# A change to a kernel

A Trainium2 kernel in raw Bass. Each change is traced through the code before it is run; then its result is given, and at the end why.

## The inputs

From the reference program:

~~~python
D_MODEL = 1024
BATCH = 1
SEQ = 512
DEPTH = 1
HEAD_DIM = 64
ROPE_THETA = 10000.0
RMS_EPS = 1e-6
NEG_INF = -1e30
Q_BLOCK = 64
A_HEADS = 8
IDX_HEADS = 8
IDX_DIM = 32
DSA_TOPK_MAX = 256
B_HEADS = 8
B_KV_HEADS = 2
B_GROUP = B_HEADS // B_KV_HEADS
CMP_LEN = 32
CMP_STRIDE = 16
CMP_HIDDEN = 128
SLC_LEN = 64
SLC_TOPN = 16
WINDOW = 512
N_GROUPS = 4
EXPERTS_PER_GROUP = 8
N_EXPERTS = N_GROUPS * EXPERTS_PER_GROUP
TOP_K_INNER = 2
D_EXPERT = 256
MOE_BLOCK = 256
IN_SPLITS = (A_HEADS * HEAD_DIM, HEAD_DIM, HEAD_DIM, IDX_HEADS * IDX_DIM, IDX_DIM, IDX_HEADS,
             B_HEADS * HEAD_DIM, 6 * B_KV_HEADS * HEAD_DIM, 3 * B_HEADS, D_MODEL, D_MODEL)
IN_WIDTH = sum(IN_SPLITS)
SPLIT_POINTS = tuple(int(v) for v in np.cumsum(IN_SPLITS)[:-1])
N_HEADS = 8
QK_NOPE_DIM = 128
QK_ROPE_DIM = 64
V_HEAD_DIM = 128
Q_LORA_RANK = 3 * D_MODEL // 8
KV_LORA_RANK = D_MODEL // 4
Q_BLOCK_2 = 128
CONV_CHANNELS = D_MODEL
CONV_WIDTH = 31
D_FF = 4 * D_MODEL
N_BRANCHES = 2
def setup_inputs(seed=0):
    out = dict(first_inputs(seed))
    for name, value in second_inputs(seed + 1).items():
        if name != "x":
            out[name + "_2"] = value
    for name, value in third_inputs(seed + 2).items():
        if name != "x":
            out[name + "_3"] = value
    return out
def setup_inputs(seed=0):
    import zlib
    import numpy as np
    out = dict(_drawn_inputs(seed))
    spreads = {}
    factors = {'b_group': 8.0, 'fox_bf_3': 4.84}
    for name, (base, spread) in spreads.items():
        noise = np.random.default_rng([zlib.crc32(name.encode()), seed]).standard_normal(out[name].shape)
        drawn = base * np.exp(spread * noise) if base else spread * noise
        out[name] = jnp.asarray(drawn.astype(out[name].dtype))
    for name, factor in factors.items():
        out[name] = (out[name] * factor).astype(out[name].dtype)
    return out
~~~

## The kernel

This version passes the check below. Parts that the changes do not touch are left out, as marked.

~~~python
from collections import deque
from contextlib import ExitStack
import numpy as np
import concourse.bass as bass
from concourse import mybir
ALU = mybir.AluOpType
ACT = mybir.ActivationFunctionType
F32 = mybir.dt.float32
F32R = mybir.dt.float32r
U32 = mybir.dt.uint32
I32 = mybir.dt.int32
AX = mybir.AxisListType.X
P = 128
L = 512
D = 1024
NT = 4
# ... lines 17 to 89 left out
        self.go, self.own, self.ends, self.name = engine, own, ends, name
# ... lines 91 to 95 left out
    def inc(self, signal, key=None, by=1):
        signal.n += by
        if key is not None:
            assert signal.at.get(key, signal.n) == signal.n, key
            signal.at[key] = signal.n
        self.last = (signal.sem, signal.n)
        return signal.sem, by
# ... lines 103 to 106 left out
class Slab:
    def __init__(self, slot, pieces, before):
        self.slot, self.pieces, self.before, self.freed, self.also = slot, pieces, before, None, []
class Norm:
    def __init__(self, tag, K, n, acc, ring, root, bank):
        self.tag, self.K, self.n, self.acc, self.ring, self.root, self.bank = tag, K, n, acc, ring, root, bank
    def square(self, k):
        return self.acc if k == 0 else self.ring[(k - 1) % len(self.ring)]
def build(nc, a, out):
    with ExitStack() as ctx:
        V, A, T = nc.vector, nc.scalar, nc.tensor
        def sb(name, shape, dt=F32):
            return ctx.enter_context(nc.sbuf_tensor(name, shape, dt))
        def signal(name):
            s = Signal(ctx.enter_context(nc.semaphore(name)))
            signals.append(s)
            return s
        signals = []
        KB = 1024
        RBASE = (nc.sbuf_base + 31) // 32 * 32
        sb("region", [P, 42 * KB + 8])
        def at(name, off, shape, dt=F32):
            return nc.alloc_sbuf_tensor_at(name, shape, dt, offset=RBASE + off)
        NSLOT = 4
        slots = [at(f"w{i}", 16 * KB * i, [P, 4096]) for i in range(NSLOT)]
        slots += [at(f"w{4 + i}", o, [P, 2048]) for i, o in enumerate((0, 8 * KB, 80 * KB, 80 * KB + 38400))]
        slots += [at(f"w{8 + i}", o, [P, n]) for i, (o, n) in enumerate(
            ((0, 2304), (9216, 2304), (18 * KB, 1024), (22 * KB, 1024), (26 * KB, 1024)))]
        slots += [at("w13", 64 * KB, [P, 4096])]
        slots += [at(f"w{14 + i}", (116 + 8 * i) * KB, [P, 2048]) for i in range(5)]
        pair = [(at(f"ws{i}h", o * KB, [P, 1024], F32R), at(f"ws{i}l", (o + 4) * KB, [P, 1024], F32R))
                for i, o in enumerate((48, 56, 160))]
        ps = [ctx.enter_context(nc.psum_tensor(f"ps{i}", [P, 512], F32)) for i in range(8)]
# ... lines 140 to 153 left out
        class Room:
            def __init__(self, base, size):
                self.base, self.size, self.top = base, size, 0
            def __call__(self, *shape):
                n = int(np.prod(shape))
# ... lines 159 to 161 left out
                return v.rearrange("p (a b) -> p a b", b=shape[1]) if len(shape) == 2 else v
        mm, tp = signal("s_mm"), signal("s_tp")
        ev, hi, own_a = signal("s_ev"), signal("s_hi"), signal("s_act")
        dv, lo, own_v = signal("s_dv"), signal("s_lo"), signal("s_dve")
        pl = signal("s_pl")
        own_p, own_s, own_t = signal("s_pool"), signal("s_sp"), signal("s_pe")
        land = [signal(f"s_land{i}") for i in range(len(slots))]
        in_con, in_rest, in_x, in_pos = signal("s_con"), signal("s_rest"), [signal(f"s_x{j}") for j in range(4)], signal("s_pos")
        in_sw, in_z = signal("s_sw"), [signal("s_z0"), signal("s_z1")]
        in_l, out_row = signal("s_l"), [signal(f"s_row{i}") for i in range(NT)]
# ... lines 172 to 187 left out
        slabs, in_slot = [], {}
        def slab(slot, pieces):
            slabs.append(Slab(slot, pieces, in_slot.get(slot)))
            in_slot[slot] = len(slabs) - 1
            return len(slabs) - 1
        def columns(slot, w, cols, K=8):
            n = sum(m for _, m in cols)
            pieces, off = [], 0
            for c0, m in cols:
                pieces.append((slots[slot][:, 0:K * n].rearrange("p (k n) -> p k n", k=K)[:, :, off:off + m],
                               w[:, c0:c0 + m].rearrange("(k p) n -> p k n", p=P)))
                off += m
            s = slab(slot, pieces)
            return s, slots[slot][:, 0:K * n].rearrange("p (k n) -> p k n", k=K)
        def landed(s):
            return land[slabs[s].slot](s)
        tiles, in_pair, next_pair, low_on_pool = [], {}, [0], set()
        def tile(s, v, K, ring=(0, 1, 2)):
            b = ring[next_pair[0] % len(ring)]
            next_pair[0] += 1
            tiles.append((s, v, K, b, in_pair.get(b)))
            in_pair[b] = len(tiles) - 1
        def stream(slot, w, cols, K=8, ring=(0, 1, 2)):
            s, v = columns(slot, w, cols, K)
            first = len(tiles)
            for c in range(0, sum(m for _, m in cols), P):
                tile(s, v[:, :, c:min(c + P, v.shape[2])], K, ring)
# ... lines 215 to 229 stand in the diff
                t = e.tile
                if t in low_on_pool:
# ... lines 232 to 238 stand in the diff
            return e.go
        def pe_tile(e, t, bank, src, arrived=None):
            e.wait_ge(*lo(("lo", t)))
            p, K = pair_of(t), tiles[t][2]
            for k in range(K):
                high, low = (s[k] if isinstance(s, list) else s[:, k, :] for s in src[0:2])
# ... lines 245 to 248 left out
                i = e.go.matmul(bank, p[1][:, k, :], high, start=False, stop=k == K - 1)
            i.then_inc(*e.inc(mm, ("tile", t)))
        def products(e, bank, pairs, key):
            n = len(pairs)
            for j, (lt, rt) in enumerate(pairs):
                i = e.go.matmul(bank, lt, rt, start=j == 0, stop=j == n - 1)
            i.then_inc(*e.inc(mm, key))
# ... lines 256 to 259 left out
        def products_at(e, items, key):
            for dst, lt, rt in items:
# ... lines 262 to 265 left out
        def turns(e, items, key):
            for dst, src in items:
                k = src.shape[0]
# ... lines 269 to 279 left out
        def pe_sum(e, N):
            e.wait_ge(*dv((N.tag, "add", N.K - 1)))
            products_at(e, [(N.bank[:, i:i + 1], N.acc[:, P * i:P * i + P], ones[:, 0:1]) for i in range(NT)], (N.tag, "sum"))
        def pe_sum_most(e, N):
            e.wait_ge(*dv((N.tag, "add", N.K - 2)))
            for i in range(NT):
                e.go.matmul(N.bank[:, i:i + 1], N.acc[:, P * i:P * i + P], ones[:, 0:1], start=i == 0, stop=False, skip_group_check=True)
        def pe_sum_last(e, N):
            e.wait_ge(*ev((N.tag, "sq", N.K - 1)))
            s = N.square(N.K - 1)
            for i in range(NT):
                m = e.go.matmul(N.bank[:, i:i + 1], s[:, P * i:P * i + P], ones[:, 0:1], start=False, stop=True, skip_group_check=True)
            m.then_inc(*e.inc(mm, (N.tag, "sum")))
        def act_root(e, N):
            e.wait_ge(*mm((N.tag, "sum")))
            e.wait_ge(*dv("eps"))
            e.go.activation(N.root, N.bank[:, 0:NT], ACT.Sqrt, bias=eps, scale=1.0 / N.n).then_inc(*e.inc(ev, (N.tag, "root")))
# ... lines 297 to 299 left out
        def pe_spread(e, N):
            e.wait_ge(*dv((N.tag, "recip")))
            items = []
            for i in range(NT):
                c = N.root[:, i:i + 1]
                items.append((N.bank[:, P * i:P * i + P], bass.AP(tensor=c.tensor, offset=c.offset, ap=[c.ap[0], [0, P]]), ident))
            products_at(e, items, (N.tag, "row"))
        def pe_gram(e, N, k, src):
            for i in range(NT):
                s = src[:, P * i:P * i + P]
                m = e.go.matmul(N.bank[:, P * i:P * i + P], s, s, start=k == 0 and i == 0, stop=k == N.K - 1 and i == NT - 1)
            m.then_inc(*e.inc(mm, (N.tag, "gram", k)))
        def dve_diagonal(e, N):
            def four(v):
                return v.rearrange("p (i n) -> p i n", i=NT)
            e.wait_ge(*mm((N.tag, "gram", N.K - 1)))
            every = bass.AP(tensor=ident.tensor, offset=ident.offset, ap=[ident.ap[0], [0, NT], *ident.ap[1:]])
# ... lines 317 to 319 left out
        def act_root_of(e, N):
            e.wait_ge(*dv((N.tag, "sum")))
            e.go.activation(N.root, N.root, ACT.Sqrt, bias=eps, scale=1.0 / N.n).then_inc(*e.inc(ev, (N.tag, "root")))
        def dve_row(e, N):
            e.wait_ge(*mm((N.tag, "row")))
        TWO = 2 * np.pi
# ... lines 326 to 328 left out
        def dve_angles(e, tag, w, pos, ang, kk):
# ... lines 330 to 332 left out
            for j, shift in ((0, 0.25), (1, 0.0)):
# ... lines 334 to 344 left out
                if shift:
                    e.go.tensor_scalar(dst, dst, float(np.pi / 2), None, ALU.add).then_inc(*e.inc(own_v))
# ... lines 347 to 354 left out
        def angle_rest(e, tag, w, j, shift, ang, kk):
# ... lines 356 to 362 left out
            if shift:
                e.go.tensor_scalar(dst, dst, float(np.pi / 2), None, ALU.add).then_inc(*e.inc(own_v))
# ... lines 365 to 373 left out
        w1 = a["w_in"]
        room = Room(arena, ARENA)
        qa, ka, va = room(4, 512), room(512), room(4, 64)
        qi, ki = room(2, 512), room(512)
        gi = room(4, 32)
        qbn, qbr = room(4, 512), room(4, 512)
        kcr, vcr = room(512), room(512)
        ksl, kwi = room(512), room(512)
        vsl, vwi = room(4, 128), room(4, 128)
# ... lines 383 to 387 left out
        mx8 = room(8)
        hid = room(2, 64)
        small_w = room(256)
        pe_b = room(2, 32)
        HP_A = 96
        hpE = pair_at("hpa", 16)
# ... lines 394 to 438 stand in the diff
        def raw_of(g):
            m = g - G_Q
            return qbn[:, m, :] if first[g][5] == "both" else tm[nth[g] % 4][:]
        def p1_sp(e):
            for j in range(4):
                e.go.dma_start(x[:, 2 * j:2 * j + 2, :], a["xT"][256 * j:256 * j + 256, :].rearrange("(k p) n -> p k n", p=P)
# ... lines 445 to 447 left out
            load_slabs(e, sA[1] + 1)
            e.go.dma_start(con[:, 256:NCONST], a["consts"][:, 256:NCONST]).then_inc(*e.inc(in_rest, "con", 16))
            src = a["positions"]
            e.go.dma_start(posi1, bass.AP(tensor=src.tensor, offset=src.offset, ap=[[0, P], [1, 512]])
                           ).then_inc(*e.inc(in_pos, 1, 16))
        def p1_act(e):
            e.tile_end = split_t[NG - 5]
# ... lines 455 to 463 left out
            for g in range(NG):
                kind, dst, b = first[g][5], first[g][6], ps[g % 4]
                if kind in ("rope", "rope32"):
                    e.wait_ge(*dv(("roped", nth[g] - 4)))
                if kind in ("rope", "rope32", "both"):
                    dst = raw_of(g)
                e.wait_ge(*p1_done(g)[0](p1_done(g)[1]))
# ... lines 471 to 479 stand in the diff
                    e.go.activation(dst, b[:], ACT.Copy, scale=f).then_inc(*e.inc(own_a))
                    e.wait_ge(*dv(("sw", r - 3) if r >= 3 else ("h1", 7)))
                    for q in range(4):
                        to, of = 32 * q, 32 * (q ^ 1)
                        e.go.activation(ps[5 + r % 3][to:to + 32, :], b[of:of + 32, :], ACT.Copy, scale=f if q % 2 else -f
                                        ).then_inc(*e.inc(ev if q == 3 else own_a, ("p1", g) if q == 3 else None))
                else:
                    e.go.activation(dst, b[:, 0:n], ACT.Copy).then_inc(*e.inc(ev, ("p1", g)))
                act_hi(e, p1_ahead(g))
                if g == NG - 2:
                    e.tile_end = gate_t[0]
                    act_hi(e, gate_t[0])
                if g == 1:
                    act_sines(e, "a1", 0)
                if g == G_VC:
                    for which, (raw, gr) in enumerate(((kcr, G_KC), (vcr, G_VC))):
                        e.wait_ge(*ev(("p1", gr)))
                        for q in range(2):
                            e.go.dma_start(z2[which][0:64, q, :], raw[64 * q:64 * q + 64, :]).then_inc(*e.inc(in_z[which], None, 16))
# ... lines 499 to 513 stand in the diff
                dve_fold(e, n1, k)
            dve_recip(e, n1)
            dve_row(e, n1)
            e.wait_ge(*in_con("con"))
            for k in range(8):
                e.go.scalar_tensor_tensor(out=h[:, k, :], in0=x[:, k, :], scalar=vcol("norm_mix", k), in1=n1.bank[:],
                                          op0=ALU.mult, op1=ALU.mult).then_inc(*e.inc(dv, ("h1", k)))
# ... lines 521 to 531 left out
            def rope(g):
                r, dst = nth[g], first[g][6]
                narrow = first[g][5] == "rope32"
# ... lines 535 to 537 left out
                e.wait_ge(*(mm(("sw", r)) if narrow else ev(("p1", g))))
                e.go.tensor_tensor(s[:], ps[5 + r % 3][:], sin, ALU.mult).then_inc(*e.inc(dv, ("sw", r)))
                c = tm[r % 4][:]
                if first[g][5] == "both" and r >= 4:
# ... lines 542 to 545 left out
            for g in range(NG):
                if g + 1 < NG:
                    dve_lo(e, p1_ahead(g + 1))
                if g in nth:
                    rope(g)
                if g == 2:
                    e.wait_ge(*in_sw("sw"))
                    for which in range(2):
                        e.go.tensor_copy(zpe[which], small_w[:, 192 + 16 * which:208 + 16 * which]
                                         ).then_inc(*e.inc(dv, "zpe" if which else None))
                if g == 6:
                    dve_angles(e, "a1", 1, posf1[:], work[0], work[1])
            e.tile_end = gate_t[0]
            dve_lo(e, gate_t[0])
        def p1_pe(e):
# ... lines 561 to 563 left out
            def swap(g):
                r = nth[g]
                e.wait_ge(*in_rest("con"))
                e.wait_ge(*ev(("p1", g)))
                if r >= 3:
                    e.wait_ge(*dv(("sw", r - 3)))
                products(e, ps[5 + r % 3][:], [(sw32, raw_of(g))], ("sw", r))
            for g in range(NG):
                s, w, c, n, i, _, _ = first[g]
                if g >= 4:
                    e.wait_ge(*ev(("p1", g - 4)))
                if g in split_t:
                    pe_tile(e, split_t[g], ps[g % 4][:], hpE, (lambda k: dv(("hpE", k))) if g == 1 else None)
                else:
                    e.wait_ge(*landed(s))
                    for k in range(8):
                        e.wait_ge(*dv(("h1", k)))
                        if i is None:
                            j = e.go.matmul(ps[g % 4][:], w[:, k, c:c + n], h[:, k, :], start=k == 0, stop=k == 7)
                        else:
                            j = e.go.matmul(ps[g % 4][:, 0:n], h[:, k, P * i:P * i + P], w[:, k, c:c + n], start=k == 0, stop=k == 7)
# ... lines 585 to 598 stand in the diff
            e.go.dma_start(small_w[:, 0:64], a["w2_k"]).then_inc(*e.inc(in_sw, None, 16))
            e.go.dma_start(small_w[:, 64:128], a["w2_k"]).then_inc(*e.inc(in_sw, None, 16))
            e.go.dma_start(small_w[:, 128:192], a["w2_v"]).then_inc(*e.inc(in_sw, None, 16))
            e.go.dma_start(small_w[:, 192:208], a["pe_kT"]).then_inc(*e.inc(in_sw, None, 16))
            e.go.dma_start(small_w[:, 208:224], a["pe_vT"]).then_inc(*e.inc(in_sw, "sw", 16))
        def cmp_taps_pe(e):
            e.wait_ge(*dv("zpe"))
# ... lines 606 to 612 stand in the diff
        def cmp_pe(e):
            e.wait_ge(*ev(("hid", 1)))
            for which in range(2):
                for g in range(2):
                    hg = hid[:, which, 31 * g:31 * g + 31]
                    lt, rt = (small_w[:, 0:128], hg) if which == 0 else (hg, small_w[:, 128:192])
                    products(e, compressed(which, g), [(lt, rt)], ("cmp", which, g))
        def cmp_hidden_act(e):
            e.wait_ge(*mm(("taps", 1)))
# ... lines 622 to 629 stand in the diff
                for g in range(2):
                    dst = kc[:, g, 0:31] if which == 0 else vc[0:31, g, :]
                    e.go.activation(dst, compressed(which, g), ACT.Copy).then_inc(*e.inc(ev, ("cmp", which, g)))
        class Turns:
            def __init__(self, keys, on_dve, banks=(2, 3), taken=None):
                self.nth = {k: j for j, k in enumerate(keys)}
                self.keys, self.on_dve, self.banks, self.other = keys, on_dve, banks, taken or {}
# ... lines 637 to 648 left out
            def pe(self, e, key, items):
                self.wait(e, key)
                turns(e, items, key)
# ... lines 652 to 661 left out
        for i in range(NT):
            units1.append(("c", i, 0))
# ... lines 664 to 673 left out
        def scores_at(t):
            i, s = t // PER + 1, t % PER
            return [(i, s), (i, s + 1)] if s < 8 and s % 2 == 0 and i < NT else []
        kept_at = {last_of[4 * i + br] + 5: (i, br) for i in range(NT) for br in (2, 3)}
        def pv_of(u):
            return u if u % PER % 2 == 0 else u + 1
        def gate_col(u):
            kind, i, hh = units1[u]
            return ones[:, 0:1] if kind == "d" else gi[:, i, 8 * BRANCH[kind] + hh:8 * BRANCH[kind] + hh + 1]
# ... lines 683 to 687 left out
        for t in range(LAST):
# ... lines 689 to 694 left out
            for i, hh in scores_at(t):
                turn_keys.append(("sc", 8 * (i - 1) + hh))
# ... lines 697 to 701 left out
        turns1 = Turns(turn_keys, lambda k: dve1[k], (3, 4), taken1)
        G0 = len(slabs)
        sG, wG = columns(4, w1, [(2240, 256)])
        tile(sG, wG[:, :, 0:P], 8, (3,))
        tile(sG, wG[:, :, P:2 * P], 8, (0, 1))
        slabs[sG].freed = (lo, ("lo", len(tiles) - 1))
# ... lines 708 to 714 stand in the diff
            for part, t in enumerate(((0, 0, 1), (3, 4, 5))[m] if m < 2 else [6 * m - 5 + 2 * s for s in range(3)]):
                gate_at.setdefault(t, []).append((m, part))
        def gate_ends(t):
            return [m for m, part in gate_at.get(t, []) if part == 2]
        def mask1(i):
            return cm(0) if i == 0 else work[i % 2][:, 0:P * (i + 1)]
        def parts1(u):
            kind, i, hh = u
            if kind == "d":
                return half(qa, 64 * (hh % 2), hh // 2), half(ka, 64 * (hh % 2))
            return half(qbr, 64 * (hh // 4), hh % 4), half(ksl if kind == "s" else kwi, 64 * (hh // 4))
        def vs1(u, j):
            kind, i, hh = u
            if kind == "d":
                return va[:, j, :]
            return (vsl if kind == "s" else vwi)[:, j, 64 * (hh // 4):64 * (hh // 4) + 64]
        def bc(name, i, n):
            v = C(name)[:, 32 * i:32 * i + 31]
            return bass.AP(tensor=v.tensor, offset=v.offset, ap=[v.ap[0], [0, n], [1, 31]])
        def wide(v, n):
            return bass.AP(tensor=v.tensor, offset=v.offset, ap=[v.ap[0], [1, 8], [0, n]])
# ... lines 736 to 744 left out
        def att1_pe(e):
            for g in range(NG - 4, NG):
                e.wait_ge(*ev(("p1", g)))
            e.wait_ge(*dv(("roped", len(turned_) - 1)))
            for which in range(2):
                for g in range(2):
                    e.wait_ge(*ev(("cmp", which, g)))
            def score(t):
# ... lines 753 to 760 left out
                else:
                    q_, k_ = parts1(units1[t])
                    scores1.wait(e, ("u", t))
                    products(e, scores1.bank(("u", t))[:, 0:n], [(q_[:, P * i:P * i + P], k_[:, 0:n])], ("s", t))
            for t in range(LAST):
# ... lines 766 to 781 left out
                for m, part in gate_at.get(t, []):
                    if part == 0:
                        e.wait_ge(*lo(("lo", gate_t[m])))
                        e.wait_ge(*ev(("gate", m - 1)))
                    p = pair_of(gate_t[m])
                    for j in range(8 * part, 8 * part + 8):
                        k, w_ = divmod(j, 3)
                        g = e.go.matmul(ps[7][:], p[w_ // 2][:, k, :], hpE[w_ % 2][:, k, :], start=j == 0, stop=j == 23)
                    if part == 2:
                        g.then_inc(*e.inc(mm, ("tile", gate_t[m])))
# ... lines 792 to 817 left out
                for i, hh in scores_at(t):
                    key = ("sc", 8 * (i - 1) + hh)
                    p0, n = 32 * (hh % 4), P * (i + 1)
                    products(e, turns1.bank(key)[:, 0:n], [(qi[p0:p0 + 32, hh // 4, P * i:P * i + P], ki[p0:p0 + 32, 0:n])], key)
# ... lines 822 to 831 left out
        def att1_act(e):
            e.tile_end = gate_t[15]
            e.wait_ge(*dv(("roped", len(turned_) - 1)))
            for t in range(LAST):
# ... lines 836 to 854 left out
                for m in gate_ends(t):
                    e.wait_ge(*mm(("tile", gate_t[m])))
# ... lines 857 to 870 left out
        def att1_dve(e):
            e.tile_end = gate_t[15]
            side = side0 = sel = None
            for t in range(LAST):
# ... lines 875 to 931 left out
                if 0 <= t - 1 < NU and units1[t - 1][0] == "c":
# ... lines 933 to 941 left out
                    e.go.tensor_tensor(R[:, 0:8], R[:, 0:8], gi[:, i, 0:8], ALU.mult).then_inc(*e.inc(own_v))
# ... lines 943 to 973 left out
        def merge_pe(e, M, src, then=None, banks=None, begun=0):
            for what, m in M.order:
# ... lines 976 to 983 left out
                if m >= 3:
                    e.wait_ge(*dv((M.tag, "prod", m - 3)))
# ... lines 986 to 990 left out
        def merge_act(e, M, ready=None, then=None):
            for n, (what, m) in enumerate(M.order):
# ... lines 993 to 1000 left out
                if what == "gate":
# ... lines 1002 to 1006 left out
                    e.go.activation(tm[m % 3][:], ps[m % 3][:], ACT.Sigmoid).then_inc(*e.inc(ev, (M.tag, "sig", m)))
                elif then is not None:
                    then(m)
        def merge_dve(e, M, then=None, between=None):
            for n, (what, m) in enumerate(M.order):
# ... lines 1012 to 1030 left out
                i.then_inc(*e.inc(dv, (M.tag, "prod", m)))
# ... lines 1032 to 1053 left out
        for j, (c, w_) in enumerate(((0, "w_br_a"), (0, "w_br_b"), (1, "w_br_a"), (1, "w_br_b"))):
# ... lines 1055 to 1074 left out
        def mixE_act(e):
# ... lines 1076 to 1078 left out
            for w_ in range(2):
                for k in range(4):
                    e.wait_ge(*dv(("kept", NT - 1, 3 - w_)))
                    e.go.activation(brE[w_][0][k], brE[w_][2][:, k, :], ACT.Copy).then_inc(*e.inc(ev, ("brE", w_, k)))
            def sigmoid(m):
                e.wait_ge(*ev(("gate", m)))
                e.go.activation(gates1[m], gates1[m], ACT.Sigmoid).then_inc(*e.inc(ev, ("sgate", m)))
            def high(k):
                e.wait_ge(*dv(("mE", k)))
                e.wait_ge(*mm(("tile", gate_t[15])))
# ... lines 1089 to 1107 left out
        def mixE_dve(e):
# ... lines 1109 to 1114 left out
            for w_ in range(2):
                for k in range(4):
                    e.wait_ge(*ev(("brE", w_, k)))
                    e.go.tensor_tensor(brE[w_][1][k], brE[w_][2][:, k, :], brE[w_][0][k].bitcast(F32), ALU.subtract
                                       ).then_inc(*e.inc(dv, ("brE", w_, k)))
# ... lines 1120 to 1143 left out
        def mixE_pe(e):
            for br in (2, 3):
                e.wait_ge(*dv(("kept", NT - 1, br)))
            idle_products(e, ps[6], 3)
            for j in range(16):
                w_ = j % 2
# ... lines 1150 to 1194 left out
        def route_sp(e):
            e.wait_ge(*mm(("cmp", 1, 1)))
            e.wait_ge(*ev(("hid", 1)))
# ... lines 1198 to 1200 left out
            e.go.dma_start(lb[:, 0:4], bass.AP(tensor=bg.tensor, offset=bg.offset, ap=[[0, P], [1, 4]])).then_inc(*e.inc(in_l, None, 16))
            e.go.dma_start(lb[:, 4:36], bass.AP(tensor=be.tensor, offset=be.offset, ap=[[0, P], [1, 32]])).then_inc(*e.inc(in_l, "l", 16))
# ... lines 1203 to 1207 left out
        def tokens_sp(e):
            e.wait_ge(*dv(("yE", 15)))
            src = a["tokens"]
            e.go.dma_start(tokens, bass.AP(tensor=src.tensor, offset=src.offset, ap=[[0, P], [1, 512]])).then_inc(*e.inc(in_tok, "tok", 16))
        def route_pe(e):
# ... lines 1213 to 1220 left out
            def count(first):
                oh = (oh1 if first else oh2).rearrange("p i n -> p (i n)")
                e.wait_ge(*dv("oh1" if first else "oh2"))
# ... lines 1224 to 1227 left out
                r.then_inc(*e.inc(mm, "count1" if first else "count"))
# ... lines 1229 to 1238 left out
            def spread_columns(bank, v, key):
                items = []
# ... lines 1241 to 1247 left out
            e.wait_ge(*ev(("row", NT - 1, 1)))
# ... lines 1249 to 1258 left out
        def route_act(e):
# ... lines 1260 to 1263 left out
            e.go.activation(r2, ps[7][:, 0:4], ACT.Sqrt, bias=eps, scale=1.0 / D).then_inc(*e.inc(ev, ("n2", "root")))
# ... lines 1265 to 1277 left out
            for k in range(2):
                e.wait_ge(*mm(("slots", k)))
                e.go.activation(slot_of[k][:], ps[6 + k][:], ACT.Copy).then_inc(*e.inc(ev, ("slots", k)))
# ... lines 1281 to 1364 left out
        def place(e, bb):
            e.wait_ge(*in_tok("tok"))
            for k in range(2):
                e.wait_ge(*ev(("slots", k)))
# ... lines 1369 to 1396 left out
        GU_SLOT, DN_SLOT = (0, 1, 2, 3, 13), (14, 15, 16, 17, 18)
# ... lines 1398 to 1400 left out
        for h_, q in moe_order:
            w_, ring_, n = ((wgu, GU_SLOT, 4096), (wdn, DN_SLOT, 2048))[q]
# ... lines 1403 to 1412 left out
        def more_sp(e):
            for h_ in range(2 * NMAIN, 2 * NB):
# ... lines 1415 to 1417 left out
                for j, _ in moe_w[h_]:
                    s = slabs[j]
                    e.wait_ge(*slabs[s.before].freed[0](slabs[s.before].freed[1]))
# ... lines 1421 to 1436 left out
        def moe_pe(e, b0, b1, begun=None):
# ... lines 1438 to 1462 left out
            for bb in range(b0, b1):
# ... lines 1464 to 1471 left out
                if bb == 0:
                    extra = begun(e)
                    for k in range(2):
                        e.wait_ge(*ev(("slots", k)))
# ... lines 1476 to 1487 left out
        def moe_act(e, b0, b1):
# ... lines 1489 to 1503 left out
            for bb in range(b0, b1):
                e.wait_ge(*mm(("gu", bb)))
                e.wait_ge(*mm(("dn", bb - 2, 1)))
                e.go.activation(tm[bb % 2][:, 0:256], ps[2][:, 0:256], ACT.Silu).then_inc(*e.inc(ev, ("silu", bb)))
# ... lines 1508 to 1600 left out
        def back_act(e):
# ... lines 1602 to 1616 left out
            e.go.activation(col[:, 1:2], eps, ACT.Sqrt).then_inc(*e.inc(own_a))
# ... lines 1618 to 1620 left out
            e.go.activation(roots[1], n4.bank[:, 0:NT], ACT.Copy, scale=1.0 / D).then_inc(*e.inc(ev, "mean4"))
            act_hi(e, qk_t[4])
            e.wait_ge(*dv("mean4"))
            e.go.activation(r2, roots[1], ACT.Sqrt, bias=eps).then_inc(*e.inc(ev, "root4"))
# ... lines 1625 to 1692 left out
        slabs[s_kv].freed = (mm, ("vv", 7))
# ... lines 1694 to 1697 left out
            slabs[tiles[t][0]].freed = (pl, ("lo", t))
# ... lines 1699 to 1702 left out
        slabs[K0].before = max(moe_w[h_][0][0] for h_ in range(2 * NMAIN) if GU_SLOT[h_ % RING] == slabs[K0].slot)
# ... lines 1704 to 1714 left out
        def p2_pe(e):
            def part(g, w, v, k0, k1, arrived):
                t = qk_t[g]
                e.wait_ge(*(hi(("hi", t)) if w == 0 else lo(("lo", t))))
# ... lines 1719 to 1822 left out
        def conv_dve(e, n):
            for _ in range(n):
# ... lines 1825 to 1827 left out
                first, summed = shared(m), cv[:, 7, :]
# ... lines 1829 to 1931 left out
        def dealt(t):
            for j, end in enumerate(fill_end):
                if t < end:
                    first = fill_end[j - 1] if j else 0
# ... lines 1936 to 1954 left out
        def fill_pe(e, upto):
            while e.fill < upto:
                j, r = P2_FILL + e.fill // 24, e.fill % 24
                if r == 0:
                    e.wait_ge(*(pl if fill_t[j] in low_on_pool else lo)(("lo", fill_t[j])))
                    if j > P2_FILL:
                        e.wait_ge(*filled(j - 1))
                p, k, w_ = pair_of(fill_t[j]), r // 3, r % 3
# ... lines 1963 to 1970 left out
        def head2_pe(e, hh, part):
            w_, w = uq[hh // 4]
            bank = head_bank(hh, part)
            if part == "qr":
# ... lines 1975 to 1977 left out
                e.wait_ge(*landed(w_))
# ... lines 1979 to 1995 left out
        def head2_act(e, hh, part):
# ... lines 1997 to 2002 left out
            if part == "qr":
                e.wait_ge(*mm(("s2", 4 * (hh - 3) + 3)))
                e.go.activation(roped_pair(hh), bank[:], ACT.Copy, scale=-SC2).then_inc(*e.inc(own_a))
                e.wait_ge(*(dv(("qr", hh - 2)) if hh else dv("kr")))
                for q in range(4):
                    to, of = 32 * q, 32 * (q ^ 1)
                    e.go.activation(tm[7][to:to + 32, :], bank[of:of + 32, :], ACT.Copy, scale=-SC2 if q % 2 else SC2
                                    ).then_inc(*e.inc(ev if q == 3 else own_a, ("qr", hh) if q == 3 else None))
# ... lines 2011 to 2115 left out
        def att2_pool(e):
            for t in range(STEPS2):
# ... lines 2118 to 2121 left out
                for j in fills_at(t):
                    if j + 2 < 16:
                        u = fill_t[j + 2]
                        e.wait_ge(*hi(("hi", u)))
                        p = pair_of(u)
                        e.go.tensor_tensor(p[1], tiles[u][1], p[0].bitcast(F32), ALU.subtract).then_inc(*e.inc(pl, ("lo", u)))
# ... lines 2128 to 2175 left out
        def ln_act(e, m):
# ... lines 2177 to 2182 left out
            if m == 7:
                for k in range(8):
                    e.wait_ge(*dv(("cvn", k)))
                    e.go.activation(cv[:, k, :], cv[:, k, :], ACT.Silu, bias=vcol("conv_ln_b_2", k)).then_inc(*e.inc(ev, ("cvs", k)))
# ... lines 2187 to 2286 left out
        def mixN_pe(e):
            banks = [ev(("e2", NU2 - 2)), ev(("e2", NU2 - 1)), turns2.taken(("t2", NU2 - 1)), ev(("vv", 7)), ev(("oT", 7)), filled(15)]
            merge_pe(e, mN[0], hpN, lambda m: ln_pe(e, m), banks, 1)
            for m in range(5, 8):
                e.wait_ge(*ev(("mNa", "sig", m)))
                e.wait_ge(*dv(("mNa", "prod", m)))
# ... lines 2293 to 2443 left out
        slabs[s].freed = (lo, ("lo", tG))
# ... lines 2445 to 2470 left out
        def gates_pe(e):
# ... lines 2472 to 2481 left out
            e.wait_ge(*lo(("lo", tG)))
# ... lines 2483 to 2493 left out
        def gates_act(e):
# ... lines 2495 to 2508 left out
            e.go.activation(e_[0:12, :], tm[0][0:12, :], ACT.Abs).then_inc(*e.inc(own_a))
            e.wait_ge(*e.last)
            e.go.activation(e_[0:12, :], e_[0:12, :], ACT.Exp, scale=-1.0).then_inc(*e.inc(own_a))
            act_hi(e, tG + 3)
            e.wait_ge(*e.last)
            e.go.activation(e_[0:12, :], e_[0:12, :], ACT.Ln, bias=1.0).then_inc(*e.inc(ev, "zln"))
# ... lines 2515 to 2527 left out
            for q in range(4):
                b = hb3[1][:, q, :]
                e.wait_ge(*dv(("M", "cv", 0, q)))
                e.go.activation(b, b, ACT.Silu).then_inc(*e.inc(ev, ("M", "silu", 0, q)))
# ... lines 2532 to 2656 left out
        def gz_portion(e, j, first_):
            if first_ == 0:
                e.wait_ge(*lo(("lo", gz_t[j])))
                e.wait_ge(*(SM.took(SM.evicted[j - 2]) if j < 2 else dv(("M", "w", 14))))
            p = pair_of(gz_t[j])
            for n in range(first_, first_ + 8):
                k, w_ = divmod(n, 3)
# ... lines 2664 to 2739 left out
        def ml_act(e):
            def exp(t):
                if 0 <= t < 16:
# ... lines 2743 to 2745 left out
                    e.go.activation(w[:, 0:n], w[:, 0:n], ACT.Exp, bias=cols3[:, i, hh:hh + 1], scale=-1.0).then_inc(*e.inc(ev, ("M", "e", t)))
            def silu(hh, m):
                b = hb3[(hh + 1) % 2][:, m, :]
                e.wait_ge(*dv(("M", "cv", hh, m)))
                e.go.activation(b, b, ACT.Silu).then_inc(*e.inc(ev, ("M", "silu", hh, m)))
# ... lines 2751 to 2858 left out
        def gz_act(e):
            for j, t in enumerate(gz_t):
# ... lines 2861 to 2863 left out
                e.go.activation(tm[j % 3][:], gz_bank(j)[:], ACT.Sigmoid if j % 4 < 2 else ACT.Silu).then_inc(*e.inc(ev, ("gz", j)))
                if j == 3:
                    e.go.activation(pick[:], ident[:, 4:12], ACT.Copy).then_inc(*e.inc(own_a))
# ... lines 2867 to 2894 left out
        def fox_pe(e):
            for m in range(5, 8):
                e.wait_ge(*ev(("m3a", "sig", m)))
                e.wait_ge(*dv(("m3a", "prod", m)))
# ... lines 2899 to 2946 left out
        def fox_act(e):
            for t in range(-1, NF):
                if 0 <= t < 32:
# ... lines 2950 to 2952 left out
                    e.go.activation(w[:, 0:n], w[:, 0:n], ACT.Exp, bias=m[:, 0:1], scale=-1.0, accum_out=m[:, 2:3]).then_inc(*e.inc(ev, ("F", "e", t)))
# ... lines 2954 to 3027 left out
        def pool_pe(e):
            e.wait_ge(*in_cw("pw"))
            for m in range(5, 8):
                e.wait_ge(*ev(("m3b", "sig", m)))
                e.wait_ge(*dv(("m3b", "prod", m)))
# ... lines 3033 to 3049 left out
        def pool_act(e):
            for g in range(4):
                for q in range(4):
                    j, k = 4 * g + q, 2 * g + q - 2
                    act_hi(e, pool_t[g][q] + 2)
                    if q >= 2:
                        e.wait_ge(*mm(("tile", pool_t[g][q])))
                        e.wait_ge(*dv(("yP", k - 4)))
                        e.go.activation(tm[k % 4][:], ps[j % 3][:], ACT.Silu).then_inc(*e.inc(ev, ("pu", j)))
# ... lines 3059 to 3094 left out
        def mix3_pe(e, n, banks):
            for w_ in banks:
                e.wait_ge(*w_)
# ... lines 3098 to 3134 left out
        def load_slabs(e, upto):
            while e.tile < upto:
                s = slabs[e.tile]
                if s.before is not None:
                    e.wait_ge(*slabs[s.before].freed[0](slabs[s.before].freed[1]))
# ... lines 3140 to 3303 left out
~~~

## The check

Each version is built for the chip and then run in the instruction-level simulator with its race detector on. The run must end, and the outputs must be finite and agree with the reference within bounds. A version can fail by a data race, a semaphore race, a deadlock, NaN or inf, wrong values, a read of memory that it has not written, or a refusal by the build. The simulator fills memory that was never written with NaN and refuses most reads of bytes that still belong to an earlier tile.

## Change 1, to the kernel above

~~~diff
--- before.py
+++ after.py
@@ -215,15 +215,18 @@
             slabs[s].freed = (lo, ("lo", len(tiles) - 1))
             return list(range(first, len(tiles)))
         def pair_of(t):
-            K, n = tiles[t][2], tiles[t][1].shape[2]
+            K, n = tiles[t][2], int(np.prod(tiles[t][1].shape[2:]))
             return [b[:, 0:K * n].rearrange("p (k n) -> p k n", k=K) for b in pair[tiles[t][3]]]
+        def as_source(p, t):
+            v = tiles[t][1]
+            return p if len(v.shape) == 3 else p.rearrange("p k (r n) -> p k r n", r=v.shape[2])
         def act_hi(e, upto):
             while e.tile <= min(upto, e.tile_end):
                 t = e.tile
                 e.wait_ge(*landed(tiles[t][0]))
                 if tiles[t][4] is not None:
                     e.wait_ge(*mm(("tile", tiles[t][4])))
-                A_(e).activation(pair_of(t)[0], tiles[t][1], ACT.Copy).then_inc(*e.inc(hi, ("hi", t)))
+                A_(e).activation(as_source(pair_of(t)[0], t), tiles[t][1], ACT.Copy).then_inc(*e.inc(hi, ("hi", t)))
                 e.tile += 1
         def dve_lo(e, upto):
             while e.tile <= min(upto, e.tile_end):
@@ -232,7 +235,7 @@
                     e.tile += 1
                     continue
                 e.wait_ge(*hi(("hi", t)))
-                p = pair_of(t)
+                p = [as_source(p_, t) for p_ in pair_of(t)]
                 e.go.tensor_tensor(p[1], tiles[t][1], p[0].bitcast(F32), ALU.subtract).then_inc(*e.inc(lo, ("lo", t)))
                 e.tile += 1
         def A_(e):
@@ -394,45 +397,45 @@
         pair.extend((at(f"wp{j}h", 80 * KB + 4 * 14336 + 8 * KB * j, [P, 1024], F32R),
                      at(f"wp{j}l", 80 * KB + 4 * 14336 + 8 * KB * j + 4 * KB, [P, 1024], F32R)) for j in range(2))
         sA, wA = zip(*[columns(4 + j, w1, [(256 * j, 256)]) for j in range(2)])
-        sD, wD = columns(3, w1, [(1448, 512)])
-        cmp_v = [slots[0][:, 2048 * j:2048 * j + 2048].rearrange("p (t n) -> p t n", n=P) for j in range(2)]
-        sT = slab(0, [(v_, a[n_].rearrange("(t p) n -> p t n", p=P)) for v_, n_ in zip(cmp_v, ("w1_k", "w1_v"))])
-        sB, wB = columns(3, w1, [(512, 64), (512, 64), (576, 64), (640, 256)])
+        sD, wD = columns(3, w1, [(1448, 384)])
         sC, wC = columns(0, w1, [(936 + 64 * m + 256 * g, 64) for m in range(4) for g in range(2)])
-        sE, wE = columns(3, w1, [(1960, 280), (928, 8), (896, 32), (896, 32), (896, 32), (896, 32)])
+        cmp_v = [slots[3][:, 2048 * j:2048 * j + 2048].rearrange("p (t n) -> p t n", n=P) for j in range(2)]
+        sT = slab(3, [(v_, a[n_].rearrange("(t p) n -> p t n", p=P)) for v_, n_ in zip(cmp_v, ("w1_k", "w1_v"))])
+        sB, wB = columns(0, w1, [(512, 64), (512, 64), (640, 256)])
+        sE, wE = columns(3, w1, [(1832, 128), (2088, 152), (928, 8), (576, 64), (1960, 128), (896, 32)])
         first = [(sA[m // 2], wA[m // 2], P * (m % 2), P, None, "rope", qa[:, m, :]) for m in range(4)]
         first += [(sD, wD, 0, P, None, "copy", kcr), (sD, wD, 128, P, None, "copy", vcr)]
         first += [(sD, wD, 256, P, None, "rope", ksl)]
-        first += [(sD, wD, 384, P, i, "copy", vsl[:, i, :]) for i in range(NT)]
-        first += [(sB, wB, 0, P, None, "rope", ka)]
-        first += [(sB, wB, 192 + P * m, P, None, "rope32", qi[:, m, :]) for m in range(2)]
-        first += [(sB, wB, 128, 64, i, "copy", va[:, i, :]) for i in range(NT)]
         G_Q = len(first)
         first += [(sC, wC, P * m, P, None, "both", qbr[:, m, :]) for m in range(4)]
-        first += [(sE, wE, 288, P, None, "rope32", ki), (sE, wE, 0, P, None, "rope", kwi)]
-        first += [(sE, wE, 128, 160, i, "gates", vwi[:, i, :]) for i in range(NT)]
+        first += [(sB, wB, 0, P, None, "rope", ka)]
+        first += [(sB, wB, 128 + P * m, P, None, "rope32", qi[:, m, :]) for m in range(2)]
+        G_KI = len(first)
+        first += [(sE, wE, 480, P, None, "rope32", ki), (sE, wE, 352, P, None, "rope", kwi)]
+        first += [(sE, wE, 0, 352, i, "gates", None) for i in range(NT)]
         NG = len(first)
-        G_KC, G_VC, G_VSL = 4, 5, 10
+        G_KC, G_VC, G_TAPS = 4, 5, G_Q + 3
         turned_ = [g for g in range(NG) if first[g][5] in ("rope", "rope32", "both")]
         nth = {g: r for r, g in enumerate(turned_)}
         split_t = {}
         for g in range(1, NG):
             if first[g][4] is None:
-                tile(first[g][0], first[g][1][:, :, first[g][2]:first[g][2] + P], 8, (3, 4))
+                v = first[g][1][:, :, first[g][2]:first[g][2] + (32 if g == G_KI else P)]
+                if g == G_KI:
+                    v = bass.AP(tensor=v.tensor, offset=v.offset, ap=[v.ap[0], v.ap[1], [0, 4], v.ap[2]])
+                tile(first[g][0], v, 8, (3, 4))
                 split_t[g] = len(tiles) - 1
         next_pair[0] = 0
         def p1_done(g):
             return (mm, ("tile", split_t[g])) if g in split_t else (mm, ("p1", g))
         def p1_ahead(g):
-            if g < G_VSL:
-                return min(g + 1, split_t[6])
-            return max([t for g_, t in split_t.items() if g_ <= g], default=-1) + 2
-        for s_, w_ in ((sD, G_VSL), (sB, G_Q - 1), (sE, NG - 1)):
-            slabs[s_].freed = p1_done(w_)
+            return min(g + 1, split_t[NG - 5])
+        for s_, w_ in ((sD, G_Q - 1), (sC, G_Q + 3), (sB, G_KI - 1)):
+            slabs[s_].freed = (lo, ("lo", split_t[w_]))
+        slabs[sE].freed = p1_done(NG - 1)
         slabs[sA[0]].freed = (mm, ("tile", split_t[1]))
         slabs[sA[1]].freed = (lo, ("lo", split_t[3]))
-        slabs[sT].also += [slabs[j].freed for j in sA]
-        slabs[sC].freed = (lo, ("lo", split_t[G_Q + 3]))
+        slabs[sC].also += [slabs[j].freed for j in sA]
         slabs[sT].freed = (mm, ("taps", 1))
         n1 = Norm("n1", 8, D, tm[0], tm[1:3], roots[0], ps[7])
         posi1, posf1 = tm[4][:].bitcast(I32), tm[5]
@@ -471,9 +474,11 @@
                 n = first[g][3] if first[g][4] is not None else 512
                 if kind == "gates":
                     i = first[g][4]
-                    e.go.activation(dst, b[:, 0:128], ACT.Copy).then_inc(*e.inc(own_a))
-                    e.go.activation(gi[:, i, 24:32], b[:, 152:160], ACT.Copy).then_inc(*e.inc(own_a))
-                    e.go.activation(gi[:, i, 0:24], b[:, 128:152], ACT.Sigmoid).then_inc(*e.inc(ev, ("p1", g)))
+                    e.go.activation(vsl[:, i, :], b[:, 0:128], ACT.Copy).then_inc(*e.inc(own_a))
+                    e.go.activation(vwi[:, i, :], b[:, 128:256], ACT.Copy).then_inc(*e.inc(own_a))
+                    e.go.activation(gi[:, i, 24:32], b[:, 280:288], ACT.Copy).then_inc(*e.inc(own_a))
+                    e.go.activation(va[:, i, :], b[:, 288:352], ACT.Copy).then_inc(*e.inc(own_a))
+                    e.go.activation(gi[:, i, 0:24], b[:, 256:280], ACT.Sigmoid).then_inc(*e.inc(ev, ("p1", g)))
                 elif kind in ("rope", "both"):
                     f = -0.125 if g < 4 or kind == "both" else 1.0
                     r = nth[g]
@@ -499,15 +504,15 @@
                             e.go.dma_start(z2[which][64:128, q, 0:511], raw[64 * q:64 * q + 64, 1:512]
                                            ).then_inc(*e.inc(in_z[which], ("z", q), 16))
                     e.last = ev(("p1", g))
-                if g == G_VSL:
+                if g == G_TAPS:
                     act_sines(e, "a1", 1)
                     cmp_hidden_act(e)
-                if g == G_VSL + 1:
+                if g == G_TAPS + 1:
                     cmp_act(e)
         def p1_dve(e):
             e.tile_end = split_t[NG - 5]
             e.go.memset(eps, 1e-6).then_inc(*e.inc(dv, "eps"))
-            for o, n in ((ZPE[0] - 480, 512), (ZPE[1], 32)):
+            for o, n in ((ZPE[0] - 480, 512), (ZPE[1], 32), (ZPE[1] + 1056, 16)):
                 e.go.memset(arena[:, o:o + n], 0.0).then_inc(*e.inc(own_v))
             e.wait_ge(*in_x[0]("x"))
             for k in range(1, 8):
@@ -585,14 +590,14 @@
                     j.then_inc(*e.inc(mm, ("p1", g)))
                 if g and first[g - 1][5] == "rope32":
                     swap(g - 1)
-                if g == G_VSL:
+                if g == G_TAPS:
                     cmp_taps_pe(e)
-                if g == G_VSL + 1:
+                if g == G_TAPS + 1:
                     cmp_pe(e)
         def taps(Z, t):
             v = arena[:, ZPE[Z] - 480 + t:ZPE[Z] - 479 + t]
-            return bass.AP(tensor=v.tensor, offset=v.offset, ap=[v.ap[0], [512, 3], [16, 31]])
-        ZPE = (12224, 13280)
+            return bass.AP(tensor=v.tensor, offset=v.offset, ap=[v.ap[0], [512, 3], [16, 32]])
+        ZPE = (12208, 13264)
         z2 = [arena[:, o + 32:o + 1056].rearrange("p (g n) -> p g n", g=2) for o in ZPE]
         zpe = [arena[:, o:o + 32].rearrange("p (t two) -> p t two", two=2)[:, :, 0] for o in ZPE]
         def cmp_sp(e):
@@ -606,7 +611,7 @@
             e.wait_ge(*landed(sT))
             for which in range(2):
                 e.wait_ge(*in_z[which](("z", 1)))
-                products(e, ps[4][:, 96 * which:96 * which + 93], [(cmp_v[which][:, t, :], taps(which, 2 * t)) for t in range(16)],
+                products(e, ps[4][:, 96 * which:96 * which + 96], [(cmp_v[which][:, t, :], taps(which, 2 * t)) for t in range(16)],
                          ("taps", which))
         def compressed(which, g):
             return ps[4][:, 192 + 32 * g:223 + 32 * g] if which == 0 else ps[4][0:31, 256 + 64 * g:320 + 64 * g]
@@ -622,8 +627,9 @@
             for which in range(2):
                 e.go.activation(pe_b[:, which, 0:1], ps[4][:, 96 * which + 30:96 * which + 31], ACT.Copy).then_inc(*e.inc(own_a))
                 e.wait_ge(*e.last)
-                e.go.activation(hid[:, which, 0:62], ps[4][:, 96 * which + 31:96 * which + 93], ACT.Silu, bias=pe_b[:, which, 0:1]
-                                ).then_inc(*e.inc(ev, ("hid", which)))
+                e.go.activation(hid[:, which, 0:62].rearrange("p (g n) -> p g n", g=2),
+                                ps[4][:, 96 * which + 32:96 * which + 96].rearrange("p (g n) -> p g n", g=2)[:, :, 0:31],
+                                ACT.Silu, bias=pe_b[:, which, 0:1]).then_inc(*e.inc(ev, ("hid", which)))
         def cmp_act(e):
             e.wait_ge(*mm(("cmp", 1, 1)))
             for which in range(2):
@@ -708,7 +714,7 @@
         gate_t = [len(tiles) - 2, len(tiles) - 1]
         gate_t += [t for c in range(1, 8) for t in stream(4 + c % 2, w1, [(2240 + 256 * c, 256)], ring=(0, 1))]
         for j in (0, 1):
-            slabs[tiles[gate_t[2 * j]][0]].also.append(slabs[sC].freed)
+            slabs[tiles[gate_t[2 * j]][0]].also.append(slabs[sB].freed)
         gates1 = ([h[:, m, :] for m in range(8)] + [kcr, vcr] + [tabs[:, j, :] for j in range(4)] + [qi[:, j, :] for j in range(2)])
         gate_at = {}
         for m in range(16):
~~~

### Trace

1. Hunks in order.
- `pair_of` takes the product of the trailing shape. `as_source` gives 4-D views to ACT's hi copy and DVE's lo subtract.
- The slabs are rebuilt: sD 384 columns (slot 3), sC (slot 0), sT (slot 3), sB 384 (slot 0), sE 512 (slot 3). The group list shrinks to NG=20. `freed`, `also` and `p1_ahead` change.
- The gates eviction makes five ACT copies from a 352-column bank.
- `G_VSL` becomes `G_TAPS` in ACT and PE. One memset of 16 words is added.
- The taps AP becomes 3x32 and `ZPE` moves down 16. The taps product is 96 wide, and the hid activation reads a 2x31 view.
- The gate slabs' `also` uses sB.

2. Column offsets. Cumulative IN_SPLITS: 512, 576, 640, 896, 928, 936, 1448, 2216, 2240. sD 1448..1832 holds kc, vc, ksl at 0, 128, 256. sB holds k twice (0..128) and qi (128..384), matching `wB, 128 + P * m`. sE: vsl 0..128, columns 2088..2240 at 128..280 (vwi 128, gates 24), 928..936 at 280..288, va (576..640) at 288..352, kwi 352..480, ki 480..512. The copies `b[:, 128:256]`, `b[:, 280:288]`, `b[:, 288:352]` and `b[:, 256:280]` name the same pieces. Slab size is 8*512=4096 words, exactly slot 3; sB uses 3072 of slot 0. The gates product is 352 fp32 columns, within one bank.

3. Is the ki tile sound? v is [P,8,32], remade as `[v.ap[0], v.ap[1], [0, 4], v.ap[2]]`, shape [P,8,4,32]. `pair_of` gets n=128, K*n=1024, the full pair buffer. The view `p k (r n)` has r=4, n=32, so each k receives ki four times, as the four 896 pieces did. PE reads the unchanged 3-D pair. DVE's operand has three free dims, and the Trainium skill's scalar-operand page calls the tensor_tensor layout three 3-D patterns; the partition count is held apart. The repeat is on a source only. Legal, as far as shown.

4. Group numbers: qa 0-3 (r 0-3), kc 4, vc 5, ksl 6 (r 4), qbr 7-10 (r 5-8), ka 11 (r 9), qi 12-13 (r 10-11), ki 14 (r 12), kwi 15 (r 13), gates 16-19. Tile index is g-1, last 14. G_TAPS=10, the same number as the old G_VSL.

5. Slab reuse. sC lies over sA (slot 0 covers slots 4 and 5): `slabs[sC].also += ...` waits for mm tile of g 1 and lo of g 3. The first covers g 0's direct read, being later on PE. sT waits lo(g 6); that subtract follows its hi copy, and all sD groups are split, so no raw reader remains. sB waits lo(g 10), likewise. sE waits ("taps",1), the last cmp_v reader. sG and the slot-5 gate slab wait sB.freed = lo(g 13); sB's own landing needed sC's release.

6. Can the ring of waits close? ACT after g makes hi for group g+2; DVE before rope(g) makes lo for group g+3, so it waits ACT's step g+1.
- First: DVE g=0 wants group 3, from ACT g=1, needing no rope.
- Middle: DVE g=7 wants lo(10), hi from ACT g=8; that eviction (r 6) waits ("sw",3), from rope(3). ACT g=9 wants hi(11), needing sB landed, needing lo(10): already made. PE taps at g=10 need sT (lo 6), z DMAs (ACT g=5) and zpe (DVE g=2). DVE g=11 wants lo(14), hi from ACT g=12, sE landed after taps: no later rope is needed.
- Last: DVE g=12 wants lo(15), hi from ACT g=13, whose raw copy waits ("roped",7), group 9. PE swap(12) follows tile 13, and rope(12) waits it after lo(15) is issued. `min(g + 1, split_t[NG - 5])` stops at 14.
No cycle among these three.

7. And SP? DVE at g=2 waits `in_sw("sw")`, filled by `cmp_sp`. sT now waits lo(g 6), tile 5, which DVE makes at g=3; before, its waits were met by tile 2. If SP issues sT before `cmp_sp`, DVE stops at g=2 and SP at sT: a deadlock. If SP calls `cmp_sp` after p1_sp, or after sD or sC, nothing cycles (sC needs only the mm tile of g 1 and lo of g 3). The call order is left out; `p1_sp` itself loads only up to `sA[1] + 1`. Open.

8. Temporaries. ACT's raw for r waits roped r-4, so tm[r%4] is free; ka r 9 writes tm[1] after rope r 5. "both" ropes r 5-8 use tm[1],[2],[3],[0] on DVE, with the `r >= 4` branch taken for all; its body is left out. Banks 5+r%3: ACT waits ("sw", r-3), and PE's swap does too. Narrow tables: angles at DVE g=6, sines at ACT g=10, first narrow rope g=12. In time.

9. Taps bounds. Base is ZPE-480+t, t even up to 30. Block 0, column 30 is ZPE+t, the pe value; column 31 reads ZPE+16..46, zpe evens or z2. Block 1 begins ZPE+32; its column 31 enters group 1's data. Block 2's column 31 reads ZPE+1056..1070. For which=0 that is 13264..13278, zpe[1], written before `dv("zpe")`. For which=1 it is 14320..14334; the new memset covers 14320..14336, and the old z2 also ended at 14336. Only even columns are read, so the unfilled z2 column 511 in the upper partitions stays unread. The memset is earlier on DVE, a strict FIFO, than the awaited zpe copy, with many DVE instructions between.

10. Outputs: 96 columns at 96*which end at 192, where `compressed` starts. The bias stays column 30. hid reads columns 32..96 as 2x32 cut to 31: window n of group g. Output 62 = 2*31, as `hg` expects at 31*g. Correct.

11. Does the zone now starting at 11728 instead of 11744 meet a room? The printed rooms sum to 11648 before the left-out lines 383 to 387, and the later small rooms total 456. The old zero zone was already at 11744; with those lines left out, where small_w lies cannot be formed. Open, but the printed lines show no clash.

12. Gates to attention: five ACT copies end with ev ("p1", g), and att1_pe waits for groups 16-19. va, vsl and vwi come earlier in ACT's FIFO. The first write into pair 0, over slot 3, follows ACT's own eviction of g 19, hence after PE's last sE read.

13. Weighing: no printed line yields a fault. The riskiest new access is the taps' 32nd column at 14320..14334, closed by `(ZPE[1] + 1056, 16)`. What remains is SP's order between sT and `cmp_sp`, a possible deadlock, and the 16-word shift in the arena. The forecast is a pass.

Verdict before the run: it passes the check (chance of passing: 76 in 100).

### Result

The version passed the check. It also gave the right result on a Trainium2 chip.

## Why change 1 passed

A near version read memory that it had not written, or went out of bounds:

~~~text
RuntimeError: Attempt to read data for sbuf tensor arena_76 (id: 72) accessed memory that's partially uninitialized
~~~

From that version to this one:

~~~diff
--- before.py
+++ after.py
@@ -513,5 +513,5 @@
             e.tile_end = split_t[NG - 5]
             e.go.memset(eps, 1e-6).then_inc(*e.inc(dv, "eps"))
-            for o, n in ((ZPE[0] - 480, 512), (ZPE[1], 32)):
+            for o, n in ((ZPE[0] - 480, 512), (ZPE[1], 32), (ZPE[1] + 1056, 16)):
                 e.go.memset(arena[:, o:o + n], 0.0).then_inc(*e.inc(own_v))
             e.wait_ge(*in_x[0]("x"))
~~~

The easiest break is the taps' new 32nd column. `taps` starts at `ZPE[Z] - 480 + t`; block 2, column 31 adds 1024 + 496, so it reads word ZPE + 1040 + t with t = 0, 2, ..., 30. `z2` ends before ZPE + 1056, so from t = 16 on the read leaves it. The old 31 columns reached ZPE + 1054 at most and stayed inside.

For Z = 0 the overrun is 13264 to 13278, which `(ZPE[1], 32)` and the `zpe` copies write. For Z = 1 it is 14320 to 14334, which only `(ZPE[1] + 1056, 16)` fills, up to 14336. The DVE issues that memset before the `zpe` copy whose `dv("zpe")` `cmp_taps_pe` awaits. The product of that column is never used: `[:, :, 0:31]` drops it.

The near version lacks only this memset range and stopped with "partially uninitialized" on `arena_76`. The message gives no columns or instruction; the likely reader is the Z = 1 taps product at t = 16. The deciding rule is the checker's, shown by the message: an input operand of a plain matmul may not touch unwritten words, even when its result is discarded.

The trace in hindsight. The forecast was right. Step 9 decided it: it found the overrun and the memset that covers it. One of its counts is false: "Block 2's column 31 reads ZPE+1056..1070". The column reads ZPE + 1040 to ZPE + 1070; only the part from t = 16 starts at ZPE + 1056. Its ranges 13264..13278 and 14320..14334 are right for the part outside `z2`.

Step 9's "with many DVE instructions between" is not what orders the memset: `cmp_taps_pe` waits for `dv("zpe")`, which a later DVE copy raises; the pass reports no race. Step 7 rested on the left-out order of sT and `cmp_sp`; the pass rules out a deadlock. Step 11 rested on left-out rooms; the pass shows no harmful overlap in this run. Step 8 left the `r >= 4` body unread. Steps 1 and 12 count "five ACT copies" in the gates eviction; the code has four `ACT.Copy` activations and one `ACT.Sigmoid`, which changes nothing in the argument.

To carry over. When a strided matmul operand is widened to a rounder count, compute the last element for every base and every tap, and find the write that covers it, even if that output column is discarded.
